# A change to a kernel

A Trainium2 kernel in Tile. Each change is traced through the code before it is run; then its result is given, and at the end why.

## The inputs

From the reference program:

~~~python
D_MODEL = 2048
BATCH = 1
SEQ = 512
DEPTH = 1
CTX_LEN = 256
GRID_W = 64
MIX_WIDTH = D_MODEL
MLSTM_HEAD_DIM = 128
MLSTM_HEADS = (MIX_WIDTH // 2) // MLSTM_HEAD_DIM
MLSTM_WIDTH = MLSTM_HEADS * MLSTM_HEAD_DIM
MLSTM_CHUNK = 128
DIFF_V_DIM = 128
DIFF_QK_DIM = DIFF_V_DIM // 2
DIFF_HEADS = (MIX_WIDTH - MLSTM_WIDTH) // DIFF_V_DIM
DIFF_WIDTH = DIFF_HEADS * DIFF_V_DIM
ROPE_FREQS = DIFF_QK_DIM // 4
ROPE_BASE = 10000.0
Q_BLOCK = 128
D_FF = 5632
CONV_W = 3
N_MOD = 6
EPS = 1e-6
OFF_MQ = 0
OFF_MK = MLSTM_WIDTH
OFF_MV = 2 * MLSTM_WIDTH
OFF_MO = 3 * MLSTM_WIDTH
OFF_MG = 4 * MLSTM_WIDTH
OFF_DQ = OFF_MG + 4 * MLSTM_HEADS
OFF_DK = OFF_DQ + DIFF_HEADS * 2 * DIFF_QK_DIM
OFF_DV = OFF_DK + DIFF_HEADS * 2 * DIFF_QK_DIM
IN_COLS = OFF_DV + DIFF_WIDTH
kernel_name = "hybrid_mlstm_diffattn_convffn_dit_block"
~~~

The reference program's inputs, by name, type and shape:

~~~text
x: float32 [1, 512, 2048]
c: float32 [1, 2048]
ctx: float32 [1, 256, 2048]
c_ctx: float32 [2048]
w_mod: float32 [1, 2048, 12288]
b_mod: float32 [1, 12288]
g_pre_mix: float32 [1, 2048]
g_post_mix: float32 [1, 2048]
w_in: float32 [1, 2048, 7200]
b_gate: float32 [1, 4, 8]
conv_qk_w: float32 [1, 3, 2048]
conv_qk_b: float32 [1, 2048]
g_mlstm: float32 [1, 1024]
lambda_q1: float32 [1, 64]
lambda_k1: float32 [1, 64]
lambda_q2: float32 [1, 64]
lambda_k2: float32 [1, 64]
g_diff: float32 [1, 128]
w_out: float32 [1, 2048, 2048]
g_pre_ffn: float32 [1, 2048]
g_post_ffn: float32 [1, 2048]
w_up: float32 [1, 2048, 11264]
conv_ffn_w: float32 [1, 3, 11264]
conv_ffn_b: float32 [1, 11264]
w_down: float32 [1, 5632, 2048]
~~~

## The kernel

This version passes the check below. Parts that the changes do not touch are left out, as marked.

~~~python
from contextlib import ExitStack
import concourse.bass as bass
import concourse.tile as tile
from concourse import mybir
F32 = mybir.dt.float32
F32R = mybir.dt.float32r
AF = mybir.ActivationFunctionType
ALU = mybir.AluOpType
AX = mybir.AxisListType
PSUM = bass.MemoryType.PSUM
DRAM = bass.MemoryType.DRAM
P = 128
D = 2048
KT = 16
TL = 512
TC = 256
TA = TL + TC
NH = 8
DFF = 5632
NFF = DFF // P
EPS = 1e-6
LAM_INIT = 0.8 - 0.6
QS = 64 ** -0.5
KS = 128 ** -0.5
MQ, MK, MV, MO, DQ, DK, DV = 0, 8, 16, 24, 32, 40, 48
MG = 56
# ... lines 27 to 33 stand in the diff
    for n, w in layout:
        out[n] = (off, off + w)
# ... lines 36 to 42 stand in the diff
    ("ident", 128), ("mf", 128), ("mb", 128), ("ones", 128), ("sel", 2),
])
class Prog:
    def __init__(self, tc, I, out):
# ... lines 47 to 66 stand in the diff
    def mm3(self, ps, whi, wlo, ahi, alo, start, stop):
        mm = self.nc.tensor.matmul
        mm(ps, whi, ahi, start=start, stop=False)
        mm(ps, whi, alo, start=False, stop=False)
        mm(ps, wlo, ahi, start=False, stop=stop)
    def setup(self, ctx):
# ... lines 73 to 80 stand in the diff
        self.ps_mm = e(tc.tile_pool(name="ps_mm", bufs=2, space=PSUM))
        self.ps_cx = e(tc.tile_pool(name="ps_cx", bufs=1, space=PSUM))
        self.ps_big = e(tc.tile_pool(name="ps_big", bufs=1, space=PSUM))
        self.ps_sm = e(tc.tile_pool(name="ps_sm", bufs=3, space=PSUM))
        self.dram = e(tc.tile_pool(name="scr", bufs=1, space=DRAM))
        self.cols = self.p_c.tile([P, NCOLS], F32, name="cols")
        self.tabs = self.p_c.tile([P, NTABS], F32, name="tabs")
        nc.sync.dma_start(self.cols, I["cols"])
        nc.sync.dma_start(self.tabs, I["tabs"])
        self.ident = self.T("ident")
        self.ones = self.T("ones")
        self.mhalf = self.p_c.tile([P, 8], F32, name="mhalf")
        nc.vector.memset(self.mhalf, -0.5)
    def C(self, n):
        a, b = COLS[n]
        return self.cols[:, a:b]
    def T(self, n):
        a, b = TABS[n]
        return self.tabs[:, a:b]
    def rstd(self, dst, ss, n, scale):
        nc = self.nc
        nc.vector.tensor_scalar(dst, ss, scale, EPS, ALU.mult, ALU.add)
# ... lines 103 to 114 stand in the diff
        pss = self.ps_sm.tile([P, 512], F32, tag="sm", name=name + "_ss")
        for j in range(n):
# ... lines 117 to 142 stand in the diff
        nc.tensor.matmul(pc[:, 2:4], res[:, 128:256], self.T("sel"), start=True, stop=True)
        a = self.C("bA")
        nc.vector.tensor_scalar(self.modc[:, kt, 0:2], pc[:, 0:2], a[:, 2 * kt:2 * kt + 1], None, ALU.add)
        nc.vector.tensor_scalar(self.modc[:, kt, 2:4], pc[:, 2:4], self.bA1[:, kt:kt + 1],
                                self.C("gpm")[:, kt:kt + 1], ALU.add, ALU.mult)
    def modulate_in(self, kt, which, x, rb, w, hi, lo):
        nc = self.nc
        s = self.modc[:, kt, 2 + which:3 + which]
        sh = self.modc[:, kt, which:which + 1]
        nc.vector.tensor_tensor(x, x, rb[:, :w], ALU.mult)
        nc.scalar.activation(hi, x, AF.Identity, bias=sh, scale=s)
        nc.vector.tensor_scalar(x, x, s, sh, ALU.mult, ALU.add)
        nc.vector.tensor_tensor(lo, x, hi.bitcast(F32), ALU.subtract)
    def modb_steps(self):
        nc, I = self.nc, self.I
        for q in range(4):
            for cc in range(4):
                acc = self.slot("macc")
                for kg in range(4):
                    raw = self.p_raw.tile([P, 2048], F32, tag="raw", name="raw")
                    nc.sync.dma_start(raw, I["wmB"][q, cc, kg])
                    for j in range(4):
                        kc = kg * 4 + j
                        c = self.csil[:, kc, 0:1]
                        r = raw[:, j * 512:(j + 1) * 512]
                        if kc == 0:
                            nc.vector.tensor_scalar(acc, r, c, None, ALU.mult)
# ... lines 170 to 206 stand in the diff
        nc.vector.memset(self.csil, 0.0)
        nc.vector.scalar_tensor_tensor(th, th, 1.0, c2, ALU.add, ALU.mult)
        nc.vector.tensor_scalar(self.csil[:, :, 0:2], th, 0.5, None, ALU.mult)
        nc.vector.tensor_scalar(self.bA1, self.C("bA").rearrange("p (k j) -> p k j", j=2)[:, :, 1], 1.0, None, ALU.add)
        lam = self.C("lam").rearrange("p (a b) -> p a b", b=64)
        lt = self.p_s.tile([P, 2, 64], F32, tag="lt", name="lt")
        l2 = self.p_s.tile([P, 2], F32, tag="l2", name="l2")
        nc.vector.tensor_tensor(lt, lam[:, 0::2, :], lam[:, 1::2, :], ALU.mult)
        nc.vector.reduce_sum(l2, lt, axis=AX.X)
# ... lines 216 to 251 stand in the diff
            nc.sync.dma_start(t.rearrange("p (k t) -> p k t", k=2), I["cT"][k // 2])
            cxs += [t[:, :TC], t[:, TC:]]
        rbc = self.rms_bcast(cxs, TC, "rc")
        self.chl = []
        for kt in range(KT):
# ... lines 257 to 298 stand in the diff
        pa = self.p_at1
        self.cos = self.slot("cos")
        self.sin = self.slot("sin")
        nc.gpsimd.dma_start(self.cos, self.I["rope"][0])
        nc.gpsimd.dma_start(self.sin, self.I["rope"][1])
        self.cw = pa.tile([P, 16, 4], F32, name="cw")
        c = self.C("cqk").rearrange("p (a b) -> p a b", b=4)
        nc.vector.tensor_scalar(self.cw[:, 0:8, :], c[:, 0:8, :], 0.5, None, ALU.mult)
        nc.vector.tensor_scalar(self.cw[:, 8:16, :], c[:, 8:16, :], 0.5 * KS, None, ALU.mult)
        self.gml = pa.tile([P, 8], F32, name="gml")
        nc.vector.tensor_scalar(self.gml, self.C("gml"), 0.5, None, ALU.mult)
        self.gdf = pa.tile([P, 1], F32, name="gdf")
        nc.vector.tensor_scalar(self.gdf, self.C("gdf"), 1.0 - LAM_INIT, None, ALU.mult)
    def gates(self, psl, psc):
        nc = self.nc
        R = 40
        bg = self.C("bg")
        pg = self.p_s
        if True:
            def g(name):
                return self.p_a3.tile([R, TA], F32, tag="a3", name=name)
# ... lines 320 to 348 left out
            ml = pg.tile([R, 6], F32, name="g_ml")
# ... lines 350 to 377 left out
                ps = self.ps_sm.tile([P, 512], F32, tag="sm", name="gt")
# ... lines 379 to 393 left out
        nc.scalar.activation(dst, src, AF.Identity, bias=w[:, 3:4], scale=w[:, 1:2])
        nc.vector.scalar_tensor_tensor(dst[:, 1:n], src[:, 0:n - 1], w[:, 0:1], dst[:, 1:n], ALU.mult, ALU.add)
        nc.vector.scalar_tensor_tensor(dst[:, 0:n - 1], src[:, 1:n], w[:, 2:3], dst[:, 0:n - 1], ALU.mult, ALU.add)
    def mlstm_qko(self, h):
        nc = self.nc
        q = self.slot("q")
        self.conv3(q, self.acc.pop(MQ + h), self.cw[:, h, :], TL)
        th = self.slot("qth")
        nc.scalar.activation(th, q, AF.Tanh)
        nc.vector.scalar_tensor_tensor(q, th, 1.0, q, ALU.add, ALU.mult)
        self.q = q
        to = self.acc.pop(MO + h)
        nc.scalar.activation(to, to, AF.Tanh, scale=0.5)
        nc.vector.tensor_scalar(to, to, 1.0, self.gml[:, h:h + 1], ALU.add, ALU.mult)
        self.to = to
        self.mrow, self.wrow = [], []
        for d in range(2):
            for i, lst in ((0, self.mrow), (1, self.wrow)):
                t = self.slot("row")
                nc.gpsimd.dma_start(t, self.row_d[i, d, h:h + 1, :].broadcast_to([P, TL]))
                lst.append(t)
    def mlstm_k(self, h, psl, psc):
        nc = self.nc
        k = self.p_a3.tile([P, 774], F32, tag="a3", name="k")
        th = self.p_a3.tile([P, 774], F32, tag="a3", name="kth")
        w = self.cw[:, 8 + h, :]
        self.conv3(k[:, 0:TC], psc, w, TC)
        self.conv3(k[:, TC:TA], psl, w, TL)
        nc.scalar.activation(th[:, :TA], k[:, :TA], AF.Tanh, scale=1.0 / KS)
        nc.vector.scalar_tensor_tensor(k[:, :TA], th[:, :TA], 1.0, k[:, :TA], ALU.add, ALU.mult)
        self.k = k
        ps = self.ps_big.tile([P, 1024], F32, tag="big", name="kt")
        for j in range(6):
            nc.tensor.transpose(ps[:, j * P:(j + 1) * P], k[:, j * P:(j + 1) * P], self.ident)
        self.kw = []
        for d in range(2):
            t = self.p_a3.tile([P, 774], F32, tag="a3", name="kw")
            r = 32 * d + h
            tv = t[:, :TA].rearrange("p (c d) -> p c d", d=P)
            pv = ps[:, :TA].rearrange("p (c d) -> p c d", d=P)
            for (a, b, s) in (((0, 5, 0),) if d == 0 else ((0, 2, 4), (3, 6, 1))):
                nc.vector.tensor_tensor(tv[:, a:b, :], pv[:, a:b, :],
                                        self.wscol[:, s:s + b - a, r:r + 1].broadcast_to([P, b - a, P]), ALU.mult)
            self.kw.append(tv)
    def v_nat(self, psl, psc, w):
        nc = self.nc
        vt = self.p_a3.tile([P, 774], F32, tag="a3", name="vt")
        nc.scalar.copy(vt[:, 0:TC], psc)
        nc.scalar.copy(vt[:, TC:TA], psl)
        ps = self.ps_big.tile([P, 1024], F32, tag="big", name="vtp")
        for j in range(6):
            nc.tensor.transpose(ps[:, j * P:(j + 1) * P], vt[:, j * P:(j + 1) * P], self.ident)
        v = self.p_a3.tile([P, 6, 129], F32, tag="a3", name="v")
# ... lines 447 to 450 left out
    def mlstm_v(self, h, psl, psc):
        self.v = self.v_nat(psl, psc, 129)
    def mlstm_rest(self, h):
        nc = self.nc
        q, k, v = self.q, self.k, self.v
        C = []
        for d in range(2):
            kw = self.kw[d]
            c = self.p_cst.tile([P, 4, 129], F32, tag="cst", name="cst")
            order = (2, 3, 4, 5) if d == 0 else (5, 4, 3, 2)
            ps = self.ps_sm.tile([P, 512], F32, tag="sm", name="st")
# ... lines 462 to 464 left out
            for i in range(3):
                blk = order[i]
                col = blk if d == 0 else blk - 2
                ps = self.ps_sm.tile([P, 512], F32, tag="sm", name="st")
                nc.tensor.matmul(ps[:, :129], kw[:, blk, :], v[:, blk, :], start=True, stop=True)
                nc.vector.scalar_tensor_tensor(c[:, i + 1, :], c[:, i, :], self.dec[:, d, h, col:col + 1],
                                               ps[:, :129], ALU.mult, ALU.add)
            C.append(c)
        pss = self.ps_sm.tile([P, 512], F32, tag="sm", name="s")
        for j in range(4):
            nc.tensor.matmul(pss[:, j * P:(j + 1) * P], k[:, TC + j * P:TC + (j + 1) * P], q[:, j * P:(j + 1) * P],
                             start=True, stop=True)
        pw, qw = [], []
        for d in range(2):
            w = self.mrow[d]
            m = self.T("mf") if d == 0 else self.T("mb")
            for j in range(4):
                col = 2 + j if d == 0 else j
                nc.vector.scalar_tensor_tensor(w[:, j * P:(j + 1) * P], self.mrow[d][:, j * P:(j + 1) * P],
                                               self.acol[:, col, 32 * d + h:32 * d + h + 1], m,
                                               ALU.subtract, ALU.max)
            nc.scalar.activation(w, w, AF.Exp, scale=-1.0)
            nc.vector.tensor_tensor(w, pss, w, ALU.mult)
            pw.append(w)
            t = self.wrow[d]
# ... lines 490 to 496 stand in the diff
            js = slice(j * P, (j + 1) * P)
            for d in range(2):
                o = po[:, d * 129:(d + 1) * 129]
                st = j if d == 0 else 3 - j
                nc.tensor.matmul(o, pw[d][:, js], v[:, 2 + j, :], start=True, stop=False)
                nc.tensor.matmul(o, qw[d][:, js], C[d][:, st, :], start=False, stop=True)
            den = self.p_s.tile([P, 2], F32, tag="den", name="den")
            fl = self.p_s.tile([P, 2], F32, tag="fl", name="fl")
            nc.vector.tensor_copy(fl[:, 0:1], self.flcol[:, 2 + j, h:h + 1])
            nc.vector.tensor_copy(fl[:, 1:2], self.flcol[:, j, 32 + h:33 + h])
            pd = po[:, 128:387:129]
            pd = po[:, :258].rearrange("p (a b) -> p a b", b=129)[:, :, 128]
            nc.vector.scalar_tensor_tensor(den, pd, -1.0, fl, ALU.mult, ALU.max)
            nc.vector.tensor_tensor(den, pd, den, ALU.max)
# ... lines 511 to 517 stand in the diff
        pt = self.ps_sm.tile([P, 512], F32, tag="sm", name="ht")
        for j in range(4):
            nc.tensor.transpose(pt[:, j * P:(j + 1) * P], hn[:, j * P:(j + 1) * P], self.ident)
        nc.vector.tensor_tensor(self.to, pt, self.to, ALU.mult)
        self.put_mix(h, self.to)
    def rope(self, dst, src):
        nc = self.nc
        t = self.slot("rot")
        nc.vector.stream_shuffle(t, src, [i ^ 16 for i in range(32)])
        nc.vector.tensor_tensor(t, t, self.sin, ALU.mult)
        nc.vector.tensor_tensor(dst, src, self.cos, ALU.mult)
        nc.vector.tensor_tensor(dst, dst, t, ALU.add)
    def diff_q(self, h):
        a = self.acc.pop(DQ + h)
        self.rope(a, a)
        self.dq = a
    def diff_k(self, h, psl, psc):
        nc = self.nc
        k = self.p_a3.tile([P, 774], F32, tag="a3", name="dk")
        nc.scalar.copy(k[:, 0:TC], psc)
        nc.scalar.copy(k[:, TC:TA], psl)
        self.rope(k[:, TC:TA], k[:, TC:TA])
        self.dk = k
    def diff_v(self, h, psl, psc):
        self.dv = self.v_nat(psl, psc, P)
    def diff_rest(self, h):
# ... lines 544 to 550 stand in the diff
            pr = []
            z = self.p_s.tile([P, 2], F32, tag="z", name="z")
            mx = self.p_s.tile([P, 2], F32, tag="mx", name="mx")
            for c in range(2):
                cs = slice(64 * c, 64 * c + 64)
                ps = self.ps_big.tile([P, 1024], F32, tag="big", name="sc")
                nc.tensor.matmul(ps[:, 0:512], q[cs, ts], k[cs, 0:512], start=True, stop=True)
                nc.tensor.matmul(ps[:, 512:TA], q[cs, ts], k[cs, 512:TA], start=True, stop=True)
                nc.vector.reduce_max(mx[:, c:c + 1], ps[:, :TA], axis=AX.X)
                nc.vector.tensor_scalar(mx[:, c:c + 1], mx[:, c:c + 1], -QS, None, ALU.mult)
                p = self.p_a3.tile([P, 774], F32, tag="a3", name="p")
                nc.scalar.activation(p[:, :TA], ps[:, :TA], AF.Exp, bias=mx[:, c:c + 1], scale=QS, accum_out=z[:, c:c + 1])
                pr.append(p)
            rz = self.p_s.tile([P, 2], F32, tag="rz", name="rz")
            cf = self.p_s.tile([P, 1], F32, tag="cf", name="cf")
            nc.vector.reciprocal(rz, z)
            nc.vector.scalar_tensor_tensor(cf, rz[:, 1:2], z[:, 0:1], self.nlam, ALU.mult, ALU.mult)
            nc.vector.scalar_tensor_tensor(pr[0][:, :TA], pr[1][:, :TA], cf, pr[0][:, :TA], ALU.mult, ALU.add)
            pt = self.ps_big.tile([P, 1024], F32, tag="big", name="pt")
            for j in range(6):
                nc.tensor.transpose(pt[:, j * P:(j + 1) * P], pr[0][:, j * P:(j + 1) * P], self.ident)
            pT = self.p_a3.tile([P, 774], F32, tag="a3", name="pT")
            nc.scalar.copy(pT[:, :TA], pt[:, :TA])
            po = self.ps_sm.tile([P, 512], F32, tag="sm", name="do")
# ... lines 575 to 581 stand in the diff
        pt = self.ps_sm.tile([P, 512], F32, tag="sm", name="ot")
        for j in range(4):
            nc.tensor.transpose(pt[:, j * P:(j + 1) * P], on[:, j * P:(j + 1) * P], self.ident)
        m = self.slot("mixd")
        nc.scalar.activation(m, pt, AF.Copy, scale=self.gdf)
        self.put_mix(8 + h, m)
    def put_mix(self, k, t):
        if k % 8 < 6:
# ... lines 590 to 693 stand in the diff
                nc.scalar.activation(u, u, AF.Silu)
                v = self.up(2 * f + 1)
                nc.vector.tensor_tensor(u, u, v, ALU.mult)
# ... lines 697 to 722 stand in the diff
    import numpy as np
    import concourse.bacc as bacc
    from concourse.bass_utils import run_bass_kernel_spmd
    f32 = np.float32
    A = {k: np.asarray(v) for k, v in inputs.items()}
    con = np.ascontiguousarray
    def colt(v):
        return v.reshape(-1, P).T
    arrays = {}
    x, cx = A["x"][0], A["ctx"][0]
    arrays["xT"] = con(x.T.reshape(KT, P, TL))
    arrays["xn"] = con(x.reshape(4, P, D))
    arrays["cT"] = con(cx.T.reshape(KT // 2, 2, P, TC).transpose(0, 2, 1, 3))
    wm = A["w_mod"][0].reshape(KT, P, 6, KT, P)
    arrays["wmA"] = con(wm[:, :, 0:2].transpose(3, 1, 0, 2, 4)).reshape(KT, P, KT * 256)
    wb = A["w_mod"][0].reshape(4, 4, P, 6, 4, 512)[:, :, :, 2:6]
    arrays["wmB"] = con(wb.transpose(3, 4, 0, 2, 1, 5)).reshape(4, 4, 4, P, 2048)
    wi = A["w_in"][0]
    g0 = 4 * 1024
    wmain = np.concatenate([wi[:, :g0], wi[:, g0 + 32:]], axis=1)
    wt = wmain.reshape(KT, P, 56, P).transpose(2, 1, 0, 3)
    wg = np.zeros((D, P), f32)
    for i, r in enumerate((0, 64, 32, 96)):
        wg[:, r:r + 8] = wi[:, g0 + 8 * i:g0 + 8 * i + 8]
# ... lines 747 to 768 stand in the diff
    put("bg", bg)
    cq = np.concatenate([A["conv_qk_w"][0], A["conv_qk_b"][0][None]], axis=0)
    put("cqk", cq.reshape(4, 16, P).transpose(2, 1, 0))
    put("gml", colt(A["g_mlstm"][0]))
    put("gdf", A["g_diff"][0])
    cf = np.concatenate([A["conv_ffn_w"][0], A["conv_ffn_b"][0][None]], axis=0)
    put("cff", cf.reshape(4, 2, NFF, P).transpose(3, 2, 1, 0))
    lam = np.concatenate([A["lambda_q1"][0], A["lambda_k1"][0], A["lambda_q2"][0], A["lambda_k2"][0]])
    put("lam", np.broadcast_to(lam, (P, 256)))
    arrays["cols"] = cols
    tabs = np.zeros((P, NTABS), f32)
    i = np.arange(P)
    tv = {
        "ident": np.eye(P), "ones": np.ones((P, P)),
        "mf": np.where(i[:, None] <= i[None, :], 0.0, 1e30),
        "mb": np.where(i[:, None] >= i[None, :], 0.0, 1e30),
        "sel": (i[:, None] % 32 == np.arange(2)[None, :]),
# ... lines 786 to 797 left out
    I = {}
    arrays = {f"in_{k}": v for k, v in arrays.items()}
    for k, v in arrays.items():
        I[k[3:]] = nc.dram_tensor(k, v.shape, mybir.dt.from_np(v.dtype), kind="ExternalInput").ap()
# ... lines 802 to 806 left out
~~~

## The check

Each version is built for the chip and then run in the instruction-level simulator with its race detector on. The run must end, and the outputs must be finite and agree with the reference within bounds. A version can fail by a data race, a semaphore race, a deadlock, NaN or inf, wrong values, a read of memory that it has not written, or a refusal by the build. The simulator fills memory that was never written with NaN and refuses most reads of bytes that still belong to an earlier tile. Tile gives a tile its slot at its first write; tiles of one tag take their slots in the order in which the code first writes them, while other ready work may be reordered; a deadlock over slots is found when the kernel is built. The race detector takes semaphore waits and drains, with what follows from them, as order. Queue order serves between TensorE's matmuls and transposes, except in the row-tile case below; on another engine it does not order a compute instruction's write after an earlier compute instruction's read, whatever the distance. It also counts as data races, when nothing orders them, two engines on one PSUM bank and 32-partition quadrant, reads included; two matmuls from different row tiles of one tiling mode into one bank and quadrant; and two Pool instructions in which different Q7 cores both read or both write the same 16 partitions, the cores being counted from each operand's start partition. A wait on an engine's compute instruction covers its earlier compute instructions. Most reads of SBUF or PSUM bytes last written under another tensor's name are refused, padding included.

## Change 1, to the kernel above

~~~diff
--- before.py
+++ after.py
@@ -27,7 +27,7 @@
 FIRST = [MQ, MQ + 1, MQ + 2, MQ + 3, MO, MO + 1, MO + 2, MO + 3, DQ, DQ + 1, DQ + 2, DQ + 3]
 KB = 2
 NKB = KT // KB
-CONST_COLS = {}
+MIXG = [[0, 1, 2, 3], [8, 9, 10, 11], [4, 5, 12, 13], [6, 7, 14, 15]]
 def _cols(layout):
     off = 0
     out = {}
@@ -36,7 +36,7 @@
         off += w
     return out, off
 COLS, NCOLS = _cols([
-    ("c2", 32), ("bA", 32), ("bBc", 32), ("gpm", 16), ("gpf", 16),
+    ("c2", 32), ("bA", 32), ("gpm", 16),
     ("bg", 1), ("cqk", 64), ("gml", 8), ("gdf", 1), ("cff", 88 * 4), ("lam", 256),
 ])
 TABS, NTABS = _cols([
@@ -47,20 +47,27 @@
         self.tc, self.nc, self.I, self.out = tc, tc.nc, I, out
     def slot(self, name, dt=F32):
         return self.p_slot.tile([P, 512], dt, tag="slot", name=name)
-    def load_w(self, src, n):
+    def load_w(self, src, n, act=False):
         raw = self.p_raw.tile([P, 2048], F32, tag="raw", name="raw")
         self.nc.sync.dma_start(raw[:, :n], src)
         his, los = [], []
-        for j in range(0, n, 512):
-            hi = self.p_w.tile([P, 512], F32R, tag="whi", name="whi")
-            lo = self.p_w.tile([P, 512], F32R, tag="wlo", name="wlo")
-            self.split(hi, lo, raw[:, j:j + 512])
+        if act:
+            bh, bl = self.act("wact"), self.act("wact")
+        for j in range(n // 512):
+            if act:
+                hi, lo = bh[:, j, :], bl[:, j, :]
+            else:
+                hi = self.p_w.tile([P, 512], F32R, tag="whi", name="whi")
+                lo = self.p_w.tile([P, 512], F32R, tag="wlo", name="wlo")
+            self.split(hi, lo, raw[:, j * 512:(j + 1) * 512])
             his.append(hi)
             los.append(lo)
         def get(o, w):
             p, q = o // 512, o % 512
             return his[p][:, q:q + w], los[p][:, q:q + w]
         return get
+    def act(self, name):
+        return self.p_act.tile([P, 4, 512], F32R, tag="act", name=name)
     def split(self, hi, lo, src):
         self.nc.scalar.copy(hi, src)
         self.nc.vector.tensor_tensor(lo, src, hi.bitcast(F32), ALU.subtract)
@@ -73,8 +80,8 @@
         nc, tc, I = self.nc, self.tc, self.I
         e = ctx.enter_context
         self.p_c = e(tc.tile_pool(name="const", bufs=1))
-        self.p_slot = e(tc.tile_pool(name="slots", bufs=36))
-        self.p_act = e(tc.tile_pool(name="acts", bufs=32))
+        self.p_slot = e(tc.tile_pool(name="slots", bufs=30))
+        self.p_act = e(tc.tile_pool(name="acts", bufs=8))
         self.p_raw = e(tc.tile_pool(name="raw", bufs=2))
         self.p_w = e(tc.tile_pool(name="w", bufs=4))
         self.p_s = e(tc.tile_pool(name="small", bufs=2))
@@ -103,12 +110,14 @@
         nc.gpsimd.tensor_tensor(dst, dst, self.mhalf[:, :n], ALU.pow)
     def rms_bcast(self, xs, w, name):
         nc = self.nc
-        acc = self.slot(name + "_acc")
+        def tmp(n):
+            return self.p_st.tile([P, 512], F32, tag=n, name=name + n, bufs=2 if n in ("rsq", "rrb") else 1)
+        acc = tmp("racc")
         for k in range(KT):
             if k == 0:
                 nc.scalar.activation(acc[:, :w], xs[0], AF.Square)
             else:
-                sq = self.slot(name + "_sq")
+                sq = tmp("rsq")
                 nc.scalar.activation(sq[:, :w], xs[k], AF.Square)
                 nc.vector.tensor_tensor(acc[:, :w], acc[:, :w], sq[:, :w], ALU.add)
         n = w // P
@@ -117,26 +126,26 @@
             nc.tensor.matmul(pss[:, j:j + 1], acc[:, j * P:(j + 1) * P], self.ones[:, 0:1], start=True, stop=True)
         r = self.p_s.tile([P, 4], F32, tag="r4", name=name + "_r")
         self.rstd(r[:, :n], pss[:, :n], n, 1.0 / D)
-        dg = self.slot(name + "_dg")
+        dg = tmp("rdg")
         for j in range(n):
             nc.vector.tensor_scalar(dg[:, j * P:(j + 1) * P], self.ident, r[:, j:j + 1], None, ALU.mult)
         psb = self.ps_sm.tile([P, 512], F32, tag="sm", name=name + "_b")
         nc.tensor.matmul(psb[:, :w], self.ones, dg[:, :w], start=True, stop=True)
-        rb = self.slot(name + "_rb")
+        rb = tmp("rrb")
         nc.scalar.copy(rb[:, :w], psb[:, :w])
         return rb
     def mod_a(self, kt):
         nc, I = self.nc, self.I
         ps = self.ps_big.tile([P, 1024], F32, tag="big", name="mod")
         for half in range(2):
-            raw = self.p_raw.tile([P, 2048], F32, tag="raw", name="raw")
+            raw = self.p_mr.tile([P, 2048], F32, tag="mraw", name="mraw")
             nc.sync.dma_start(raw, I["wmA"][kt, :, half * 2048:(half + 1) * 2048])
             for j in range(8):
                 kc = half * 8 + j
                 q = kc % 4
                 nc.tensor.matmul(ps[32 * q:32 * q + 32, :256], self.csil[:, kc, :], raw[:, j * 256:(j + 1) * 256],
                                  start=kc < 4, stop=kc >= 12, skip_group_check=True, tile_position=(0, 32 * q))
-        res = self.slot("mod_res")
+        res = self.p_st.tile([P, 256], F32, tag="mres", name="mres")
         nc.scalar.copy(res[:, :256], ps[:, :256])
         pc = self.ps_cx.tile([P, 512], F32, tag="cx", name="modc")
         nc.tensor.matmul(pc[:, 0:2], res[:, 0:128], self.T("sel"), start=True, stop=True)
@@ -170,37 +179,25 @@
                         else:
                             nc.vector.scalar_tensor_tensor(acc, r, c, acc, ALU.mult, ALU.add)
                     yield
-                pc = self.ps_cx.tile([P, 512], F32, tag="cx", name="modc2")
-                ks = slice(cc * 4, cc * 4 + 4)
-                if q in (1, 2):
-                    for j in range(4):
-                        nc.tensor.matmul(pc[:, j:j + 1], acc[:, j * P:(j + 1) * P], self.ones[:, 0:1], start=True, stop=True)
-                    b = self.C("bBc")[:, (q - 1) * 16 + cc * 4:(q - 1) * 16 + cc * 4 + 4]
-                    if q == 1:
-                        nc.vector.tensor_tensor(self.sh2[:, ks], pc[:, :4], b, ALU.add)
-                    else:
-                        nc.vector.tensor_tensor(self.s2[:, ks], pc[:, :4], b, ALU.add)
-                        nc.vector.scalar_tensor_tensor(self.s2[:, ks], self.s2[:, ks], 1.0, self.C("gpf")[:, ks], ALU.add, ALU.mult)
-                else:
-                    g = 0 if q == 0 else 1
-                    cs = slice(cc * 512, (cc + 1) * 512)
-                    rb, rg = self.slot("rb"), self.slot("rg")
-                    nc.gpsimd.dma_start(rb[0:1, :], I["rows"][g:g + 1, cs])
-                    nc.gpsimd.dma_start(rg[0:1, :], I["rows"][2 + g:3 + g, cs])
-                    nc.tensor.matmul(pc[0:1, :], self.ones[:, 0:1], acc, start=True, stop=True)
-                    nc.vector.tensor_tensor(rb[0:1, :], pc[0:1, :], rb[0:1, :], ALU.add)
-                    nc.vector.tensor_tensor(rb[0:1, :], rb[0:1, :], rg[0:1, :], ALU.mult)
-                    nc.gpsimd.dma_start(self.gg_d[g:g + 1, cs], rb[0:1, :])
+                pc = self.ps_sm.tile([P, 512], F32, tag="sm", name="modr")
+                cs = slice(cc * 512, (cc + 1) * 512)
+                rb = self.slot("rb")
+                nc.gpsimd.dma_start(rb[0:1, :], I["rows"][q:q + 1, cs])
+                nc.tensor.matmul(pc[0:1, :], self.ones[:, 0:1], acc, start=True, stop=True)
+                nc.vector.tensor_tensor(rb[0:1, :], pc[0:1, :], rb[0:1, :], ALU.add)
+                if q != 1:
+                    rg = self.slot("rg")
+                    nc.gpsimd.dma_start(rg[0:1, :], I["rows"][4 + q:5 + q, cs])
+                    nc.vector.scalar_tensor_tensor(rb[0:1, :], rb[0:1, :], 1.0 if q == 2 else 0.0, rg[0:1, :], ALU.add, ALU.mult)
+                nc.gpsimd.dma_start(self.gg_d[q:q + 1, cs], rb[0:1, :])
     def phase_in(self):
         nc, I = self.nc, self.I
         pc = self.p_c
         self.modc = pc.tile([P, KT, 4], F32, name="modc_sb")
         self.bA1 = pc.tile([P, KT], F32, name="bA1")
         self.csil = pc.tile([P, KT, 32], F32, name="csil")
-        self.sh2 = pc.tile([P, KT], F32, name="sh2")
-        self.s2 = pc.tile([P, KT], F32, name="s2")
         self.nlam = pc.tile([P, 1], F32, name="nlam")
-        self.gg_d = self.dram.tile([2, D], F32, name="gg_d")
+        self.gg_d = self.dram.tile([4, D], F32, name="gg_d")
         c2 = self.C("c2").rearrange("p (k j) -> p k j", j=2)
         th = self.p_s.tile([P, KT, 2], F32, tag="cth", name="cth")
         nc.scalar.activation(th, c2, AF.Tanh, scale=0.5)
@@ -216,36 +213,93 @@
         nc.scalar.activation(l2, l2, AF.Exp)
         nc.vector.tensor_tensor(self.nlam, l2[:, 1:2], l2[:, 0:1], ALU.subtract)
         nc.vector.tensor_scalar(self.nlam, self.nlam, -LAM_INIT, None, ALU.add)
+        self.steps = self.modb_steps()
+        self.nstep = 0
+        self.mix = [None] * KT
+        self.mix_d = self.dram.tile([KT, P, TL], F32, name="mix_d")
+        self.acc_d = self.dram.tile([48, P, TL], F32, name="acc_d")
+        self.acc = {}
+        with self.tc.tile_pool(name="start", bufs=2) as self.p_st, \
+                self.tc.tile_pool(name="mraw", bufs=3) as self.p_mr:
+            self.startup()
+            for base in (MQ, MO, DQ):
+                self.lat_tile(base + 4)
+            self.spill([b + h for h in (1, 2, 3, 4) for b in (MQ, MO, DQ)])
+            self.context()
+        with self.tc.tile_pool(name="at1", bufs=1) as self.p_at1, \
+                self.tc.tile_pool(name="cst", bufs=2) as self.p_cst, \
+                self.tc.tile_pool(name="a3", bufs=11) as self.p_a3:
+            self.attn_setup()
+            psl, psc = self.proj(MG, True)
+            self.gates(psl, psc)
+            for h in range(NH):
+                for base in (MQ, MO, DQ):
+                    if h >= 5:
+                        self.lat_tile(base + h)
+                    elif h >= 1:
+                        t = self.slot("accr")
+                        nc.gpsimd.dma_start(t, self.acc_d[base + h])
+                        self.acc[base + h] = t
+                self.mlstm_qko(h)
+                if h % 2 == 0:
+                    self.step(48)
+                self.mlstm_k(h, *self.proj(MK + h, True))
+                self.mlstm_v(h, *self.proj(MV + h, True))
+                self.mlstm_rest(h)
+                self.diff_q(h)
+                self.diff_k(h, *self.proj(DK + h, True))
+                self.diff_v(h, *self.proj(DV + h, True))
+                self.diff_rest(h)
+    def step(self, limit):
+        if self.nstep < limit:
+            self.nstep += 1
+            next(self.steps, None)
+    def lat_tile(self, m):
+        ps, _ = self.proj(m, False)
+        self.acc[m] = self.slot("acc")
+        self.nc.scalar.copy(self.acc[m], ps)
+    def spill(self, ms):
+        for m in ms:
+            self.nc.gpsimd.dma_start(self.acc_d[m], self.acc.pop(m))
+    def startup(self):
+        nc, I = self.nc, self.I
         xs = []
         for k in range(KT):
             t = self.slot("xT")
             nc.sync.dma_start(t, I["xT"][k])
             xs.append(t)
         rb = self.rms_bcast(xs, TL, "rx")
-        self.lhi, self.llo = [], []
-        acc = {}
+        self.ah = [self.act("lhi") for _ in range(4)]
+        self.al = [self.act("llo") for _ in range(4)]
+        def prep(kt):
+            self.mod_a(kt)
+            hi, lo = self.hl(kt)
+            self.modulate_in(kt, 0, xs[kt], rb, TL, hi, lo)
+        for kt in range(KB):
+            prep(kt)
+        n = 0
         for kb in range(NKB):
-            for kt in range(kb * KB, (kb + 1) * KB):
-                self.mod_a(kt)
-                hi = self.p_act.tile([P, 512], F32R, tag="act", name="lhi")
-                lo = self.p_act.tile([P, 512], F32R, tag="act", name="llo")
-                self.modulate_in(kt, 0, xs[kt], rb, TL, hi, lo)
-                self.lhi.append(hi)
-                self.llo.append(lo)
             for half in range(2):
                 get = self.load_w(I["w0"][kb, half], 1536)
+                if kb + 1 < NKB:
+                    for kt in range((kb + 1) * KB + half * KB // 2, (kb + 1) * KB + (half + 1) * KB // 2):
+                        prep(kt)
                 for j in range(6):
                     m = FIRST[half * 6 + j]
-                    ps = self.ps_mm.tile([P, 512], F32, tag="mm", name="mm")
+                    n += 1
+                    if n % 5 < 2:
+                        ps = self.ps_mm.tile([P, 512], F32, tag="mm", name="mm0")
+                    else:
+                        ps = self.ps_sm.tile([P, 512], F32, tag="sm", name="mm0")
                     for k2 in range(KB):
-                        kt = kb * KB + k2
-                        self.mm3(ps, *get((j * KB + k2) * P, P), self.lhi[kt], self.llo[kt], k2 == 0, k2 == KB - 1)
+                        self.mm3(ps, *get((j * KB + k2) * P, P), *self.hl(kb * KB + k2), k2 == 0, k2 == KB - 1)
                     if kb == 0:
-                        acc[m] = self.slot("acc")
-                        nc.scalar.copy(acc[m], ps)
+                        self.acc[m] = self.slot("acc")
+                        nc.scalar.copy(self.acc[m], ps)
                     else:
-                        nc.vector.tensor_tensor(acc[m], ps, acc[m], ALU.add)
-        self.acc = acc
+                        nc.vector.tensor_tensor(self.acc[m], ps, self.acc[m], ALU.add)
+    def context(self):
+        nc, I = self.nc, self.I
         cxs = []
         for k in range(0, KT, 2):
             t = self.slot("cT")
@@ -257,42 +311,22 @@
             t = self.slot("chl", F32R)
             self.modulate_in(kt, 1, cxs[kt], rbc, TC, t[:, :TC], t[:, TC:])
             self.chl.append(t)
-        self.steps = self.modb_steps()
-        self.mix = [None] * KT
-        self.mix_d = self.dram.tile([KT, P, TL], F32, name="mix_d")
-        self.attn_setup()
-        psl, psc = self.proj(MG, True)
-        self.gates(psl, psc)
-        for h in range(NH):
-            if h >= 4:
-                for base in (MQ, MO, DQ):
-                    psl, _ = self.proj(base + h, False)
-                    acc[base + h] = self.slot("acc")
-                    nc.scalar.copy(acc[base + h], psl)
-            self.mlstm_qko(h)
-            self.mlstm_k(h, *self.proj(MK + h, True))
-            self.mlstm_v(h, *self.proj(MV + h, True))
-            self.mlstm_rest(h)
-            self.diff_q(h)
-            self.diff_k(h, *self.proj(DK + h, True))
-            self.diff_v(h, *self.proj(DV + h, True))
-            self.diff_rest(h)
-        for _ in self.steps:
-            pass
+    def hl(self, kt):
+        return self.ah[kt // 4][:, kt % 4, :], self.al[kt // 4][:, kt % 4, :]
     def proj(self, m, with_ctx):
         get = self.load_w(self.I["w1"][m], 2048)
         psl = self.ps_mm.tile([P, 512], F32, tag="mm", name="mm")
-        for kt in range(KT):
-            self.mm3(psl, *get(kt * P, P), self.lhi[kt], self.llo[kt], kt == 0, kt == KT - 1)
         psc = None
         if with_ctx:
-            psc = self.ps_cx.tile([P, 512], F32, tag="cx", name="cx")
-            for kt in range(KT):
-                c = self.chl[kt]
-                self.mm3(psc[:, :TC], *get(kt * P, P), c[:, :TC], c[:, TC:], kt == 0, kt == KT - 1)
-            psc = psc[:, :TC]
-        for _ in range(2):
-            next(self.steps, None)
+            psc = self.ps_cx.tile([P, 512], F32, tag="cx", name="cx")[:, :TC]
+        for g in range(4):
+            for kt in range(4 * g, 4 * g + 4):
+                self.mm3(psl, *get(kt * P, P), *self.hl(kt), kt == 0, kt == KT - 1)
+            if with_ctx:
+                for kt in range(4 * g, 4 * g + 4):
+                    c = self.chl[kt]
+                    self.mm3(psc, *get(kt * P, P), c[:, :TC], c[:, TC:], kt == 0, kt == KT - 1)
+        self.step(48)
         return psl, psc
     def attn_setup(self):
         nc = self.nc
@@ -490,7 +524,6 @@
             nc.gpsimd.tensor_tensor(t, q, t, ALU.mult)
             qw.append(t)
         hn = self.slot("hn")
-        sq = self.slot("hsq")
         ss = self.p_s.tile([P, 4], F32, tag="hss", name="hss")
         for j in range(4):
             po = self.ps_sm.tile([P, 512], F32, tag="sm", name="o")
@@ -511,7 +544,7 @@
             nc.vector.reciprocal(den, den)
             nc.scalar.activation(hn[:, js], po[:, 0:P], AF.Copy, scale=den[:, 0:1])
             nc.vector.scalar_tensor_tensor(hn[:, js], po[:, 129:257], den[:, 1:2], hn[:, js], ALU.mult, ALU.add)
-            nc.scalar.activation(sq[:, js], hn[:, js], AF.Square, accum_out=ss[:, j:j + 1])
+            nc.scalar.activation(self.junk(), hn[:, js], AF.Square, accum_out=ss[:, j:j + 1])
         self.rstd(ss, ss, 4, 1.0 / P)
         h3 = hn.rearrange("p (a b) -> p a b", b=P)
         nc.vector.tensor_tensor(h3, h3, ss.unsqueeze(2).broadcast_to([P, 4, P]), ALU.mult)
@@ -544,7 +577,6 @@
         nc = self.nc
         q, k, v = self.dq, self.dk, self.dv
         on = self.slot("on")
-        sq = self.slot("osq")
         ss = self.p_s.tile([P, 4], F32, tag="oss", name="oss")
         for t in range(4):
             ts = slice(t * P, (t + 1) * P)
@@ -575,7 +607,7 @@
             for j in range(6):
                 nc.tensor.matmul(po[:, :P], pT[:, j * P:(j + 1) * P], v[:, j, 0:P], start=j == 0, stop=j == 5)
             nc.scalar.activation(on[:, ts], po[:, :P], AF.Copy, scale=rz[:, 0:1])
-            nc.scalar.activation(sq[:, ts], on[:, ts], AF.Square, accum_out=ss[:, t:t + 1])
+            nc.scalar.activation(self.junk(), on[:, ts], AF.Square, accum_out=ss[:, t:t + 1])
         self.rstd(ss, ss, 4, 1.0 / P)
         o3 = on.rearrange("p (a b) -> p a b", b=P)
         nc.vector.tensor_tensor(o3, o3, ss.unsqueeze(2).broadcast_to([P, 4, P]), ALU.mult)
@@ -590,104 +622,134 @@
             self.nc.gpsimd.dma_start(self.mix_d[k], t)
         else:
             self.mix[k] = t
+    def junk(self):
+        return self.p_s.tile([P, P], F32, tag="junk", name="junk")
     def get_mix(self, k):
         if self.mix[k] is None:
             self.mix[k] = self.slot("mixr")
             self.nc.gpsimd.dma_start(self.mix[k], self.mix_d[k])
         return self.mix[k]
-    def nat_group(self, wsrc, acts, y, first):
-        nc = self.nc
+    def nat_unit(self, get, acts, tt, y, cc, first, pool, tag):
+        nc = self.nc
+        ts = slice(tt * P, (tt + 1) * P)
+        ps = pool.tile([P, 512], F32, tag=tag, name="nat")
+        for j in range(4):
+            self.mm3b(ps, acts[0][j][:, ts], acts[1][j][:, ts], *get(j * 512, 512), j == 0, j == 3)
+        if first:
+            y[tt][cc] = self.slot("y")
+            nc.scalar.copy(y[tt][cc], ps)
+        else:
+            nc.vector.tensor_tensor(y[tt][cc], ps, y[tt][cc], ALU.add)
+    def nat_group(self, wsrc, acts, y, first, pool, tag):
         for cc in range(4):
             get = self.load_w(wsrc(cc), 2048)
             for tt in range(4):
-                ts = slice(tt * P, (tt + 1) * P)
-                ps = self.ps_sm.tile([P, 512], F32, tag="sm", name="nat")
-                for j, (hi, lo) in enumerate(acts):
-                    self.mm3b(ps, hi[:, ts], lo[:, ts], *get(j * 512, 512), j == 0, j == 3)
-                if first:
-                    y[tt][cc] = self.slot("y")
-                    nc.scalar.copy(y[tt][cc], ps)
-                else:
-                    nc.vector.tensor_tensor(y[tt][cc], ps, y[tt][cc], ALU.add)
+                self.nat_unit(get, acts, tt, y, cc, first, pool, tag)
+    def nat_last(self, wsrc, acts, y, pool, tag, n_act, each, post):
+        gets = [self.load_w(wsrc(cc), 2048, act=cc < n_act) for cc in range(4)]
+        for tt in range(4):
+            for cc in range(4):
+                self.nat_unit(gets[cc], acts, tt, y, cc, False, pool, tag)
+                each(tt, cc)
+            post(tt)
     def mm3b(self, ps, ahi, alo, whi, wlo, start, stop):
         mm = self.nc.tensor.matmul
         mm(ps, ahi, whi, start=start, stop=False)
         mm(ps, ahi, wlo, start=False, stop=False)
         mm(ps, alo, whi, start=False, stop=stop)
-    def row_stats(self, tiles, name):
-        nc = self.nc
-        ss = self.p_s.tile([P, 4], F32, tag="rs4", name=name)
-        r = self.p_s.tile([P, 1], F32, tag="rs1", name=name + "r")
-        for cc in range(4):
-            sq = self.slot("rsq")
-            nc.scalar.activation(sq, tiles[cc], AF.Square, accum_out=ss[:, cc:cc + 1])
-        nc.vector.reduce_sum(r, ss, axis=AX.X)
+    def stat(self, ss, cc, t):
+        self.nc.scalar.activation(self.junk5(), t, AF.Square, accum_out=ss[:, cc:cc + 1])
+    def junk5(self):
+        return self.p_x.tile([P, 512], F32, tag="junk5", name="junk5", bufs=2)
+    def stat_done(self, ss):
+        r = self.p_s.tile([P, 1], F32, tag="rs1", name="rs1")
+        self.nc.vector.reduce_sum(r, ss, axis=AX.X)
         self.rstd(r, r, 1, 1.0 / D)
         return r
-    def load_gg(self, g):
+    def load_row(self, g):
         out = []
         for cc in range(4):
-            t = self.slot("gg")
+            t = self.p_x.tile([P, 512], F32, tag="row", name="row", bufs=12)
             self.nc.sync.dma_start(t, self.gg_d[g:g + 1, cc * 512:(cc + 1) * 512].broadcast_to([P, 512]))
             out.append(t)
         return out
+    def new_ss(self):
+        return self.p_s.tile([P, 4], F32, tag="ss4", name="ss4", bufs=4)
     def phase_out(self):
         nc, I = self.nc, self.I
-        self.y = [[None] * 4 for _ in range(4)]
-        mh, ml = [], []
-        for k in range(KT):
-            hi = self.p_act.tile([P, 512], F32R, tag="act", name="mhi")
-            lo = self.p_act.tile([P, 512], F32R, tag="act", name="mlo")
-            self.split(hi, lo, self.get_mix(k))
-            mh.append(hi)
-            ml.append(lo)
-        for g in range(4):
-            self.nat_group(lambda cc: I["wo"][cc, g], [(mh[4 * g + j], ml[4 * g + j]) for j in range(4)], self.y, g == 0)
-        gg = self.load_gg(0)
-        self.hhi = [self.p_act.tile([P, 512], F32R, tag="act", name="hhi") for _ in range(KT)]
-        self.hlo = [self.p_act.tile([P, 512], F32R, tag="act", name="hlo") for _ in range(KT)]
+        self.y = y = [[None] * 4 for _ in range(4)]
         self.x1_d = self.dram.tile([4, P, D], F32, name="x1_d")
-        for tt in range(4):
-            ts = slice(tt * P, (tt + 1) * P)
-            r = self.row_stats(self.y[tt], "r1")
-            x1 = []
+        rows = {}
+        ssy = [self.new_ss() for _ in range(4)]
+        def each(tt, cc):
+            self.stat(ssy[tt], cc, y[tt][cc])
+            nc.vector.tensor_tensor(y[tt][cc], y[tt][cc], rows[0][cc], ALU.mult)
+        def post(tt):
+            r = self.stat_done(ssy[tt])
+            ss = self.p_s.tile([P, 4], F32, tag="ssx", name="ssx")
+            xs = []
             for cc in range(4):
                 xn = self.slot("xn")
                 cs = slice(cc * 512, (cc + 1) * 512)
                 nc.sync.dma_start(xn, I["xn"][tt, :, cs])
-                y = self.y[tt][cc]
-                nc.vector.scalar_tensor_tensor(y, y, r, gg[cc], ALU.mult, ALU.mult)
-                nc.vector.tensor_tensor(xn, xn, y, ALU.add)
-                nc.sync.dma_start(self.x1_d[tt, :, cs], xn)
-                x1.append(xn)
-            r2 = self.row_stats(x1, "r2")
+                nc.vector.scalar_tensor_tensor(xn, y[tt][cc], r, xn, ALU.mult, ALU.add)
+                self.stat(ss, cc, xn)
+                nc.gpsimd.dma_start(self.x1_d[tt, :, cs], xn)
+                xs.append(xn)
+            r2 = self.stat_done(ss)
             for cc in range(4):
-                nc.vector.tensor_scalar(x1[cc], x1[cc], r2, None, ALU.mult)
+                nc.vector.scalar_tensor_tensor(y[tt][cc], xs[cc], r2, rows[2][cc], ALU.mult, ALU.mult)
+                nc.vector.tensor_tensor(y[tt][cc], y[tt][cc], rows[1][cc], ALU.add)
+        for g in range(4):
+            hi, lo = self.act("mhi"), self.act("mlo")
+            for j, k in enumerate(MIXG[g]):
+                self.split(hi[:, j, :], lo[:, j, :], self.get_mix(k))
+            acts = ([hi[:, j, :] for j in range(4)], [lo[:, j, :] for j in range(4)])
+            if g < 3:
+                self.nat_group(lambda cc: I["wo"][cc, g], acts, y, g == 0, self.ps_mm, "mm")
+            else:
+                for q in (0, 1, 2):
+                    rows[q] = self.load_row(q)
+                self.nat_last(lambda cc: I["wo"][cc, g], acts, y, self.ps_mm, "mm", 3, each, post)
+        self.ah = [self.act("hhi") for _ in range(4)]
+        self.al = [self.act("hlo") for _ in range(4)]
+        for tt in range(4):
+            ts = slice(tt * P, (tt + 1) * P)
+            for cc in range(4):
                 pt = self.ps_sm.tile([P, 512], F32, tag="sm", name="xt")
                 for j in range(4):
-                    nc.tensor.transpose(pt[:, j * P:(j + 1) * P], x1[cc][:, j * P:(j + 1) * P], self.ident)
-                hf = self.slot("hf")
-                for j in range(4):
-                    k = cc * 4 + j
-                    js = slice(j * P, (j + 1) * P)
-                    s, sh = self.s2[:, k:k + 1], self.sh2[:, k:k + 1]
-                    nc.scalar.activation(self.hhi[k][:, ts], pt[:, js], AF.Identity, bias=sh, scale=s)
-                    nc.vector.tensor_scalar(hf[:, js], pt[:, js], s, sh, ALU.mult, ALU.add)
-                    nc.vector.tensor_tensor(self.hlo[k][:, ts], hf[:, js], self.hhi[k][:, ts].bitcast(F32), ALU.subtract)
+                    nc.tensor.transpose(pt[:, j * P:(j + 1) * P], y[tt][cc][:, j * P:(j + 1) * P], self.ident)
+                pt = pt.rearrange("p (a b) -> p a b", b=P)
+                self.split(self.ah[cc][:, :, ts], self.al[cc][:, :, ts], pt)
     def up(self, m):
         get = self.load_w(self.I["wu"][m], 2048)
         ps = self.ps_mm.tile([P, 512], F32, tag="mm", name="mm")
         for kt in range(KT):
-            self.mm3(ps, *get(kt * P, P), self.hhi[kt], self.hlo[kt], kt == 0, kt == KT - 1)
-        u = self.slot("u")
+            self.mm3(ps, *get(kt * P, P), *self.hl(kt), kt == 0, kt == KT - 1)
+        u = self.p_x.tile([P, 512], F32, tag="u", name="u", bufs=4)
         c = self.C("cff").rearrange("p (a b) -> p a b", b=4)
         self.conv3(u, ps, c[:, m, :], TL)
+        self.step(64)
         return u
     def phase_ffn(self):
         nc, I = self.nc, self.I
-        self.y = [[None] * 4 for _ in range(4)]
-        for g in range(NFF // 4):
-            acts = []
+        self.y = y = [[None] * 4 for _ in range(4)]
+        rows = []
+        ssy = [self.new_ss() for _ in range(4)]
+        def each(tt, cc):
+            self.stat(ssy[tt], cc, y[tt][cc])
+            nc.vector.tensor_tensor(y[tt][cc], y[tt][cc], rows[cc], ALU.mult)
+        def post(tt):
+            r = self.stat_done(ssy[tt])
+            for cc in range(4):
+                x1 = self.slot("x1")
+                cs = slice(cc * 512, (cc + 1) * 512)
+                nc.sync.dma_start(x1, self.x1_d[tt, :, cs])
+                nc.vector.scalar_tensor_tensor(x1, y[tt][cc], r, x1, ALU.mult, ALU.add)
+                nc.sync.dma_start(self.out[tt, :, cs], x1)
+        NG = NFF // 4
+        for g in range(NG):
+            acts = ([], [])
             for j in range(4):
                 f = g * 4 + j
                 u = self.up(2 * f)
@@ -697,26 +759,18 @@
                 hi = self.slot("fhi", F32R)
                 lo = self.slot("flo", F32R)
                 self.split(hi, lo, u)
-                acts.append((hi, lo))
-            self.nat_group(lambda cc: I["wd"][g, cc], acts, self.y, g == 0)
-        gg = self.load_gg(1)
-        for tt in range(4):
-            r = self.row_stats(self.y[tt], "r3")
-            for cc in range(4):
-                x1 = self.slot("x1")
-                cs = slice(cc * 512, (cc + 1) * 512)
-                nc.sync.dma_start(x1, self.x1_d[tt, :, cs])
-                y = self.y[tt][cc]
-                nc.vector.scalar_tensor_tensor(y, y, r, gg[cc], ALU.mult, ALU.mult)
-                nc.vector.tensor_tensor(x1, x1, y, ALU.add)
-                nc.sync.dma_start(self.out[tt, :, cs], x1)
+                acts[0].append(hi)
+                acts[1].append(lo)
+            if g == NG - 1:
+                rows += self.load_row(3)
+                self.nat_last(lambda cc: I["wd"][g, cc], acts, y, self.ps_sm, "sm", 4, each, post)
+            else:
+                self.nat_group(lambda cc: I["wd"][g, cc], acts, y, g == 0, self.ps_sm, "sm")
     def build(self):
         with ExitStack() as ctx:
             self.setup(ctx)
-            with self.tc.tile_pool(name="at1", bufs=1) as self.p_at1, \
-                    self.tc.tile_pool(name="cst", bufs=2) as self.p_cst, \
-                    self.tc.tile_pool(name="a3", bufs=7) as self.p_a3:
-                self.phase_in()
+            self.phase_in()
+            self.p_x = ctx.enter_context(self.tc.tile_pool(name="ext", bufs=2))
             self.phase_out()
             self.phase_ffn()
 def kernel(**inputs):
@@ -747,22 +801,21 @@
     arrays["w1"] = con(np.concatenate([wt, wg.reshape(KT, P, 1, P).transpose(2, 1, 0, 3)], axis=0)).reshape(57, P, 2048)
     w0 = wt[np.array(FIRST)].reshape(2, 6, P, NKB, KB, P)
     arrays["w0"] = con(w0.transpose(3, 0, 2, 1, 4, 5)).reshape(NKB, 2, P, 6 * KB * P)
-    arrays["wo"] = con(A["w_out"][0].reshape(4, 4, P, 4, 512).transpose(3, 0, 2, 1, 4)).reshape(4, 4, P, 2048)
+    wo = A["w_out"][0].reshape(KT, P, 4, 512)[np.array(MIXG)]
+    arrays["wo"] = con(wo.transpose(3, 0, 2, 1, 4)).reshape(4, 4, P, 2048)
     wu = A["w_up"][0].reshape(KT, P, 2, NFF, P)
     arrays["wu"] = con(wu.transpose(3, 2, 1, 0, 4)).reshape(2 * NFF, P, 2048)
     wd = A["w_down"][0].reshape(NFF // 4, 4, P, 4, 512)
     arrays["wd"] = con(wd.transpose(0, 3, 2, 1, 4)).reshape(NFF // 4, 4, P, 2048)
     bm = A["b_mod"][0].reshape(6, D)
-    arrays["rows"] = con(np.stack([bm[2], bm[5], A["g_post_mix"][0], A["g_post_ffn"][0]]))
+    arrays["rows"] = con(np.stack([bm[2], bm[3], bm[4], bm[5], A["g_post_mix"][0], bm[3], A["g_pre_ffn"][0], A["g_post_ffn"][0]]))
     cols = np.zeros((P, NCOLS), f32)
     def put(n, v):
         a, b = COLS[n]
         cols[:, a:b] = v.reshape(P, b - a)
     put("c2", np.stack([colt(A["c"][0]), colt(A["c_ctx"])], axis=2))
     put("bA", np.stack([colt(bm[0]), colt(bm[1])], axis=2))
-    put("bBc", np.concatenate([colt(bm[3]), colt(bm[4])], axis=1))
     put("gpm", colt(A["g_pre_mix"][0]))
-    put("gpf", colt(A["g_pre_ffn"][0]))
     bg = np.zeros((P,), f32)
     for i, r in enumerate((0, 64, 32, 96)):
         bg[r:r + 8] = A["b_gate"][0][i]
~~~

### Trace

1. The diff, hunk by hunk.
 - `MIXG` is added; `COLS` loses "bBc" and "gpf".
 - `load_w` gains `act`, with `[P, 4, 512]` tiles of tag "act".
 - Pools: slots 36 to 30, acts 32 x 2 KiB to 8 x 8 KiB.
 - `rms_bcast` uses `p_st` tags racc, rsq, rdg, rrb; `mod_a` uses mraw and mres.
 - `modb_steps` ends each (q, cc) in a "sm" bank and writes `gg_d[q, cs]`, with `gg_d` now `[4, D]`.
 - `phase_in` is split into `startup`, `spill`, `context` and the head loop. `for _ in self.steps: pass` is removed and `step(limit)` is added.
 - `proj` interleaves latent and context matmul groups.
 - The squares in the heads go to tag "junk".
 - `nat_unit`, `nat_last`, `stat` and `load_row` are new; `nat_group`, `phase_out` and `phase_ffn` are rewritten over them.
 - `up` calls `step(64)`. a3 goes from 7 to 11, and pool "ext" is added.
 - The host arrays `wo` and `rows` are rearranged.

2. Columns. NCOLS = 32+32+16+1+64+8+1+352+256 = 762. The host drops the puts of "bBc" and "gpf" too, and no printed reader of either name is left. `rows` has 8 rows: bm2, bm3, bm4, bm5, g_post_mix, bm3, g_pre_ffn, g_post_ffn. `4 + q` gives 4, 6, 7 for q = 0, 2, 3, which are the right gains; row 5 is skipped by `if q != 1`. For q = 2, (pc + b + 1) * g is right. This closes.

3. Space, in bytes per partition. Slots 30*2048 = 61440; acts 8*8192 = 65536; raw 16384; whi and wlo 16384: 159744. Const: cols 3072, tabs 2080, mhalf 32, modc 256, bA1 64, csil 2048, nlam 32 = 7584. Small is about 3300. The base is about 170650.
 - Startup adds 12288 + 2048 (mres) + 24576 = 38912, in all about 209560 against about 212800, which fits.
 - Attention adds 11*3104 = 34144 and cst of about 4160, in all about 208950. About 4000 is left for at1: cw, gml and gdf take 320, and the gate columns stand in omitted lines. Three tables of 6*40*4 = 960 and a `dec` of 384 would make 3584, just inside. The exact total cannot be formed. Against the old kernel, slots fall by 12288, a3 rises by 12416, const falls by about 320 and junk adds 1024, so growth is under 1 KiB.
 - Ext adds 24576 + 8192 + 4096 = 36864, which is less than the attention pools.

4. Slots. Can 30 jam?
 - Startup: 16 xT + 12 acc = 28, with the temporaries in `p_st`.
 - The three `lat_tile` calls follow the release of the xT tiles. `spill` pops 12 of 15.
 - Context: 3 acc + 1 macc + 8 cT + 16 chl = 28.
 - Head 7: 16 chl + cos + sin + 2 kept mixes = 20, then q, to, dq = 23, four rows = 27, macc 28, rb and rg 30. The rb/rg pair frees once its DMA has gone, and needs nothing later. hn comes after the row steps. This closes at exactly 30.

5. Act tiles. `ah` and `al` fill 8 in startup. In `phase_out` at g = 3, mhi and mlo are 2 and `nat_last` with n_act = 3 takes 6, in all 8. The fourth cc takes 4 whi and 4 wlo, the whole of `p_w`. The hhi/hlo tiles are written afterwards, once all `nat_unit` matmuls have read. In the last FFN group the 8 wact tiles wait only for the last `up` matmuls, which precede them. No cycle.

6. PSUM. Banks: mm 2, cx 1, big 1 tile of 4096 B = 2 banks, sm 3, in all 8. In `proj`, psl and psc accumulate interleaved; would a start clear the other's bits? The Trainium skill's PSUM page says that a first matmul clears bits over its own 2 KiB bank only. psl is in an mm bank and psc in the cx bank, so this closes.

7. Operands. `self.split(self.ah[cc][:, :, ts], self.al[cc][:, :, ts], pt)` has `[P, 4, 128]` on both sides, one PSUM input on VectorE and an SBUF output. k = 4*cc + j matches `hl`. The MIXG permutation is applied to `wo` and to `get_mix(k)` alike; 6, 7, 14, 15 are the kept mixes. `mod_a` keeps its column tiles. All legal.

8. Who writes `gg_d` before `load_row`? The generator body is, per (q, cc), four kg trips each ending in `yield`, and only after the kg loop comes `nc.gpsimd.dma_start(self.gg_d[q:q + 1, cs], rb[0:1, :])`. So the write for a pair runs on the `next` call after its fourth yield.
 - Call 1 stops at yield 1 (q0, cc0, kg0).
 - Call 4 stops at yield 4, with nothing written. Call 5 writes `gg_d[0, 0:512]`, then stops at yield 5.
 - Call 17 writes `gg_d[0, 1536:2048]`.
 - Call 48 stops at yield 48, which is q = 2, cc = 3, kg = 3. The last write done by then is that of (2, 2), made on call 45. The write of (2, 3) needs call 49.

9. How many calls are made before `phase_out`? `proj` calls: 3 `lat_tile`, 1 for MG, 8*4 = 32 in the heads, 3*3 = 9 for h = 5, 6, 7, in all 45. The `if h % 2 == 0` steps add 4, giving 49 requests. But `if self.nstep < limit:` with limit 48 lets through only nstep = 0..47, so 48 `next` calls. Request 49 does nothing.

10. Does anything else advance the generator? `self.step(64)` stands in `up`, called only from `phase_ffn`, after `phase_out`. The drain loop was removed. `nat_group`, `nat_last` and `load_row` do not step. So `for q in (0, 1, 2): rows[q] = self.load_row(q)` reads `gg_d[2:3, 1536:2048]` with no earlier writer in program order. The write comes later, in the first `up`; a dependency tracker can only order it after this read. The bytes are certain to be unwritten, on every schedule.

11. Does the data matter? `rows[2][3]` multiplies `xs[3]` into `y[tt][3]`, which is transposed into `ah[3]` and feeds every up projection. The bytes are NaN in the simulator, so nothing masks it.

12. The same at the end: 88 `up` calls raise nstep from 48 to 64, and call 64 stops at yield 64 (q3, cc3, kg3). The write of `gg_d[3, 1536:2048]` needs call 65, which never comes. `rows += self.load_row(3)` then reads 512 elements that no instruction writes at all. This is a second, independent fault of the same kind.

13. Remaining places. `acc_d` is written by `spill` for heads 1 to 4 and read back for h = 1..4; head 0 stays in slots; heads 5 to 7 are computed fresh. `x1_d` is written in `post` before the FFN reads it. `ssy` columns are written by `stat` before `stat_done`. These close.

14. Weighing. The certain fault is the off-by-one between yields and the code after the last yield. The DMA in `load_row(2)` takes a quarter row of `gg_d` that was never written, and it is met before the row 3 case. A space refusal in the at1 region is possible but unsupported. If the never-written read is not itself refused, NaN follows from it. The forecast is a read of unwritten memory.

Verdict before the run: it reads memory that it has not written, or goes out of bounds (chance of passing: 4 in 100).

### Result

The version produced NaN or inf.

~~~text
NonfiniteError: gg_d_97 has 65536 nan elements, 100%
~~~

## Trying a fix

Steps 8 to 11 found it: the 65536 elements of `gg_d_97` are one `[P, 512]` broadcast, 128 * 512, wholly NaN, fitting `rows[2][3]`. The pair's last yield must follow its write; that place also cures step 12's row 3.

~~~diff
--- before.py
+++ after.py
@@ -179,5 +179,6 @@
                         else:
                             nc.vector.scalar_tensor_tensor(acc, r, c, acc, ALU.mult, ALU.add)
-                    yield
+                    if kg < 3:
+                        yield
                 pc = self.ps_sm.tile([P, 512], F32, tag="sm", name="modr")
                 cs = slice(cc * 512, (cc + 1) * 512)
@@ -191,4 +192,5 @@
                     nc.vector.scalar_tensor_tensor(rb[0:1, :], rb[0:1, :], 1.0 if q == 2 else 0.0, rg[0:1, :], ALU.add, ALU.mult)
                 nc.gpsimd.dma_start(self.gg_d[q:q + 1, cs], rb[0:1, :])
+                yield
     def phase_in(self):
         nc, I = self.nc, self.I
~~~

Each pair still takes four calls, so call 48 now writes the last quarter of row 2 and call 64 that of row 3. No tile is added; `rb` and `rg` merely come one call earlier. At calls 16, 20, 24, 32 and 40 the count reaches 28 of 30 slots, and `macc` no longer stays live through `phase_out`. The remaining risk is a fault in the output phases that the NaN hid. Chance of passing: 88 in 100.

The patched version passed the check.

The run confirms the cure: the outputs are finite and within bounds, though the patched version was not run on a chip. The two hunks ran only together. No overlap or part of the change is given up. The forecast's 28 slots "At calls 16, 20, 24, 32 and 40" is false for 20, 24 and 32: there q is 1, no `rg` is taken, and the count is 27.

## Why change 1 failed

The deciding rule comes from the code: a generator runs the lines after a `yield` only when it is resumed. Before the change, each `proj` made two `next` calls, 90 in all against 64 yields, so the generator ran to its end inside `phase_in` and the yield's place did not matter. That unwritten memory holds NaN is the check's stated rule. A chip would be harmed too, by the code alone: the up projections would use leftover DRAM bytes (not run).

The trace in hindsight. The cause was right, the form of failure was not. Steps 8 and 9 decided it.

Step 14 rightly named the unwritten read but forecast the wrong report for it: the run reported NaN on the `gg_d` read, the alternative that step itself allowed.

Step 4 overcounts in "This closes at exactly 30": in head 7 the write falls on call 45, before `mlstm_qko` takes its rows, so in code order `rb` and `rg` do not stand beside them there.

Step 12's second fault is real by the code, and the patched version does not have it. Step 3 guessed the gate columns in omitted lines. Both versions have the same pools, and the patched one was built and ran to the end, which settles the doubt about space; that change 1 was itself built and reached the simulator settles the one about slots.

To carry over. When a drain loop over a generator is replaced by a counted number of `next` calls, check what stands after the last `yield` of each unit: the count must reach the write, not only the yield before it. Compare the admitted calls with the first reader of each row.
